# A change to a kernel

A Trainium2 kernel in raw Bass. Each change is traced through the code before it is run; then its result is given, and at the end why.

## The inputs

From the reference program:

~~~python
D_MODEL = 1024
BATCH = 1
SEQ = 512
DEPTH = 2
N_META = 16
EPS = 1e-6
A_HEADS = 4
A_WIDTH = D_MODEL
A_HEAD_DIM = A_WIDTH // A_HEADS
A_CHUNK = 64
B_WIDTH = D_MODEL
B_BLOCKS = 8
B_BLOCK_DIM = B_WIDTH // B_BLOCKS
B_CONV = 4
LRU_C = 8.0
C_HEADS = D_MODEL // 128
C_QK_DIM = D_MODEL // (2 * C_HEADS)
C_V_DIM = 2 * C_QK_DIM
ROT_DIM = C_QK_DIM // 4
ROPE_THETA = 500000.0
Q_BLOCK = 128
D_FF = 4 * D_MODEL
N_AB = (DEPTH + 1) // 2
N_C = DEPTH // 2
AB_SPLITS = [A_WIDTH, A_WIDTH, A_WIDTH, A_WIDTH, A_HEADS, A_HEADS, B_WIDTH, B_WIDTH]
AB_IN = sum(AB_SPLITS)
C_SPLITS = [C_HEADS * 2 * C_QK_DIM, C_HEADS * 2 * C_QK_DIM, C_HEADS * C_V_DIM]
C_IN = sum(C_SPLITS)
HEAD_DIM = 64
N_EVEN = (DEPTH + 1) // 2
N_ODD = DEPTH // 2
NORM_EPS = 1e-6
D_FF_2 = ((8 * D_MODEL // 3 + 255) // 256) * 256
POOL_WINDOWS = (2, 4, 8, 16)
POOL_GROUPS = len(POOL_WINDOWS)
POOL_WIDTH = D_MODEL // 4
POOL_GC = POOL_WIDTH // POOL_GROUPS
ATTN_Q_HEADS = (3 * D_MODEL // 4) // HEAD_DIM
def setup_inputs(seed=0):
    out = dict(first_inputs(seed))
    for name, value in second_inputs(seed + 1).items():
        if name != "x":
            out[name + "_2"] = value
    return out
def setup_inputs(seed=0):
    import zlib
    import numpy as np
    out = dict(_drawn_inputs(seed))
    spreads = {}
    factors = {'lru_b_r': 64.0,
     'lru_b_i': 52.262,
     'ev_sink_2': 8.0,
     'cv_dw_b_2': 6.577,
     'cv_ln_g_2': 4.577,
     'cv_ln_b_2': 26.56,
     'ssm_conv_b_2': 3.775,
     'ssm_D_2': 10.31,
     'ssm_norm_w_2': 5.222}
    for name, (base, spread) in spreads.items():
        noise = np.random.default_rng([zlib.crc32(name.encode()), seed]).standard_normal(out[name].shape)
        drawn = base * np.exp(spread * noise) if base else spread * noise
        out[name] = jnp.asarray(drawn.astype(out[name].dtype))
    for name, factor in factors.items():
        out[name] = (out[name] * factor).astype(out[name].dtype)
    return out
~~~

## The kernel

This version passes the check below. Parts that the changes do not touch are left out, as marked.

~~~python
import math
from contextlib import ExitStack
import numpy as np
import concourse.bass as bass
from concourse import mybir
P = 128
D = 1024
DT = D // P
META = 16
SEQ = 512
# ... lines 11 to 16 stand in the diff
ROT1, THETA1 = C_QK // 4, 500000.0
LAMBDA_INIT = 0.8 - 0.6 * math.exp(-0.3)
FF1_PARTS = [8, 8, 8, 8]
# ... lines 20 to 22 left out
HD = 64
# ... lines 24 to 27 left out
SSM_HEADS, SSM_GROUPS = 16, 4
EPS = 1e-6
BIG = 1e30
CHUNKS = {}
def _plan():
    n = 0
    def take(name, count):
# ... lines 35 to 41 stand in the diff
        take(f"mlp0_up{p}", f)
        take(f"mlp0_down{p}", 8)
    for name, count in (("cq", 8), ("ck", 8), ("cv", 8), ("c_out", 8)):
        take(name, count)
    for p, f in enumerate(FF1_PARTS):
# ... lines 47 to 53 left out
    for name, count in (("eu", 2), ("ek", 2), ("ev", 2), ("eq", 6), ("e_out", 8)):
# ... lines 55 to 57 left out
    for name, count in (("ga", 4), ("gb", 4), ("dt", 1), ("xbc", 16), ("z", 8), ("o_out_g", 8), ("o_out_y", 8)):
# ... lines 59 to 63 left out
VEC = {}
def _vecs():
    n = 0
    for name, cols in (("norm_mix", 16), ("norm_mlp", 16), ("norm_final", 8), ("mlstm_norm", 8), ("conv_w", 32),
                       ("conv_b", 8), ("b_r", 8), ("b_i", 8), ("lam", 8), ("subln", 1), ("norm_w_2", 96),
                       ("pool_scale", 2), ("dw_w", 4 * CONV_K), ("dw_b", 4), ("ln_g", 4), ("ln_b", 4),
                       ("sconv_w", 64), ("sconv_b", 16), ("ssm_d", 8), ("ssm_norm", 8), ("i_bias", 1),
                       ("f_bias", 1), ("a_log", 32), ("dt_bias", 32), ("sink", 12), ("c_lambda", 256)):
        VEC[name] = n
# ... lines 73 to 84 left out
def build(nc, xT, weights, vecs, mats, lru_w, pool_w, rope1, rope2, pool_inv, out):
    f32, f32r = mybir.dt.float32, mybir.dt.float32r
    ALU, ACT, AX = mybir.AluOpType, mybir.ActivationFunctionType, mybir.AxisListType
    tt, stt, ts = nc.vector.tensor_tensor, nc.vector.scalar_tensor_tensor, nc.vector.tensor_scalar
    mm = nc.tensor.matmul
    ctx = ExitStack()
    with ctx:
# ... lines 92 to 99 left out
        YH, YL = sb("y_hi", [P, DT, T1], f32r), sb("y_lo", [P, DT, T1], f32r)
# ... lines 101 to 104 left out
        ident = sb("ident", [P, P])
        MATS = sb("mats", [P, 8, P])
        mask_ge, mask_le, rot1, rot2 = (MATS[:, i, :] for i in range(4))
        dup = [MATS[:, 4 + i, :] for i in range(2)]
        rot_dup = [MATS[:, 6 + i, :] for i in range(2)]
        ones = sb("ones", [P, P])
        V = sb("vecs_sb", [P, VEC["end"]])
        PW = sb("pool_w_sb", [P, 2, P])
        ROPE = sb("rope_sb", [P, 2, T1])
        SM = sb("small", [P, 64])
        ident_b, mask_b = sb("ident_bf16", [P, P], mybir.dt.bfloat16), sb("mask_bf16", [P, P], mybir.dt.bfloat16)
        C_SUM = sb("c_sums", [P, 34])
        COL = sb("columns", [P, 144])
        RS, ACC = sb("scale", [P, T1]), sb("square_sum", [P, T1])
        ar_at = nc.sbuf_base
        AR = sb("arena", [P, 35 * T1])
# ... lines 121 to 125 left out
        mask_gb = sb("mask_ge_bf16", [P, P], mybir.dt.bfloat16)
        def area(at, tiles, width=T1):
            return AR[:, at * T1:at * T1 + tiles * width].rearrange("p (f t) -> p f t", t=width)
        G = ctx.enter_context(nc.psum_tensor("psum", [P, 8, 512], f32))
        GF = G[:, :, :].rearrange("p b n -> p (b n)")
# ... lines 131 to 136 left out
        def vec(name, i=0, rows=P):
            return V[0:rows, VEC[name] + i:VEC[name] + i + 1]
# ... lines 139 to 143 left out
        tile_done, psum_free = sem("tile_done"), sem("psum_free")
# ... lines 145 to 152 left out
        h_ready, h_high, h_low = sem("h_ready"), sem("h_high"), sem("h_low")
        silu_done = sem("silu_done")
        ones_ready = sem("ones_ready")
# ... lines 156 to 163 stand in the diff
            "e_pt", "e_ptc", "e_ptd", "e_pv", "e_o", "e_ot", "inv_loaded",
            "o_dt", "o_ab", "o_tr", "o_ft", "o_cv", "o_si", "o_xt", "o_xc", "o_cb", "o_cc", "o_xs", "o_of", "o_oe", "o_bc",
            "o_gp", "o_w", "o_m", "o_y", "o_yd", "o_z", "o_g", "o_gc", "o_mu", "o_xm", "o_sl")}
# ... lines 167 to 171 left out
        def acc(n, c):
            s = (n + c) % slots(n)
            return G[:, 2 * s:2 * s + 2, 0:T1 // 2] if is1(n) else G[:, s:s + 1, 0:T2]
        def toks(ap, n):
            return ap.rearrange("p (a t) -> p a t", a=2 if is1(n) else 1)
        def width(n):
            return T1 if is1(n) else T2
        def fours(eng, count, step, peel=False, start=0):
            full = count // 4
# ... lines 181 to 199 left out
        def pieces(c0, c1):
            return [(a, b) for a, b in ((c0, min(c1, 512)), (max(c0, 512), c1)) if a < b]
# ... lines 202 to 278 left out
        def product(pe, n, count, hi, lo, kt=8, start=0, follow=False, parts=None):
# ... lines 280 to 304 left out
        def act_idle(act, n, count, start=0):
            def step(i, c):
                if n + c + 2 + 4 * (i if isinstance(i, int) else 0) < N_CHUNKS:
                    split_high(act, n + 2, i, c)
            fours(act, count, step, peel=(n + count + 2 > N_CHUNKS), start=start)
# ... lines 310 to 318 left out
        def take_scaled(dve, n, count, dst, offset=0):
            w = width(n)
            take(dve, n, count, lambda ps, i, c: tt(toks(dst[:, 4 * i + c, offset:offset + w], n), ps,
                                                    toks(RS[:, 0:w], n), ALU.mult))
# ... lines 323 to 412 left out
        def root_dve(dve, name, w, scale=1.0):
# ... lines 414 to 850 left out
        def ffn_act(act, i):
            first_act(act, f"f{i}", CHUNKS[f"ffn{i}_up0"])
            for p, f in enumerate(FF2_PARTS):
                n = CHUNKS[f"ffn{i}_up{p}"]
                def work(j, c):
                    act.wait_ge(psum_free, 4 * j + n + c + 1 + 4)
# ... lines 857 to 859 left out
                    else:
                        nc.scalar.activation(YH[:, 2 * j + c // 2, 0:T2], SCR[:, c // 2, 0:T2],
                                             ACT.Copy).then_inc(h_high, 1)
# ... lines 863 to 872 left out
        def ffn_dve(dve, i):
            first_dve(dve, f"f{i}", CHUNKS[f"ffn{i}_up0"])
            for p, f in enumerate(FF2_PARTS):
                n, (s, _) = CHUNKS[f"ffn{i}_up{p}"], SPLIT_AT[f"ffn{i}_{p}"]
                u = i * sum(FF2_PARTS) + sum(FF2_PARTS[:p])
                def step(j, c):
                    if c % 2:
                        dve.wait_ge(silu_done, 2 * j + u + c // 2 + 1)
                    dve.wait_ge(tile_done, 4 * j + n + c + 1)
                    if c % 2 == 0:
                        tt(SCR[:, 2 + c // 2, 0:T2], acc(n, c)[:, 0, :], RS[:, 0:T2], ALU.mult).then_inc(psum_free, 1)
                        return
                    tt(SCR[:, c // 2, 0:T2], acc(n, c)[:, 0, :], SCR[:, 2 + c // 2, 0:T2],
                       ALU.mult).then_inc(psum_free, 1)
                    dve.drain()
                    dve.wait_ge(h_high, 2 * j + s + c // 2 + 1)
                    tt(YL[:, 2 * j + c // 2, 0:T2], SCR[:, c // 2, 0:T2], YH[:, 2 * j + c // 2, 0:T2],
                       ALU.subtract).then_inc(h_low, 1)
                fours(dve, 2 * f, step)
                if p == 0:
                    take_scaled(dve, CHUNKS[f"ffn{i}_down{p}"], 8, YF)
                elif p < len(FF2_PARTS) - 1:
                    take_scaled_add(dve, CHUNKS[f"ffn{i}_down{p}"], 8, YF, T2)
            def finish(ps, f, c):
                tt(ps, ps, RS[:, c], ALU.mult)
                dve.drain()
                return tt(YF[:, f, c], YF[:, f, c], ps, ALU.add)
# ... lines 900 to 910 stand in the diff
            dve.drain()
            ts(out, w, 1.0 / 15, None, ALU.mult)
            dve.drain()
# ... lines 914 to 919 stand in the diff
            dve.drain()
        XB = AR[:, 0:DT * (T1 + 3)].rearrange("p (f t) -> p f t", t=T1 + 3)
        XC, GATE = area(9, 2), area(11, 8)
        LRU_W = AR[:, 19 * T1:19 * T1 + 16 * P].rearrange("p (f m) -> p f m", m=P)
        RG, IG, AE, TH, UU, VV = (area(23 + i, 1)[:, 0, :] for i in range(6))
        DECAY = SM[:, 0:8]
        MQ, MK = area(11, 8), area(0, 8)
        def lru_act(act):
            nc.scalar.activation(SM[:, 8:16], V[:, VEC["lam"]:VEC["lam"] + 8], ACT.Abs)
            act.drain()
            nc.scalar.activation(SM[:, 16:24], SM[:, 8:16], ACT.Exp, scale=-1.0).then_inc(st["lru_sp"], 1)
            act_idle(act, CHUNKS["xb"], 8, start=1)
            def step(i, c):
                split_high(act, CHUNKS["gate"] + 2, i, c)
                act.wait_ge(psum_free, 4 * i + CHUNKS["gate"] + c + 1 + 4)
# ... lines 935 to 938 left out
            for f in range(DT):
# ... lines 940 to 943 left out
                nc.scalar.activation(IG, GF[:, 3072:3072 + T1], ACT.Sigmoid,
                                     bias=vec("b_i", f)).then_inc(st["lru_sg"], 1)
                act.drain()
                nc.scalar.activation(AE, RG, ACT.Exp, scale=DECAY[:, f:f + 1])
                nc.scalar.activation(TH, RG, ACT.Tanh, scale=DECAY[:, f:f + 1]).then_inc(st["lru_ex"], 1)
                nc.scalar.activation(SM[:, 62:63], ones[:, 0:1], ACT.Sqrt)
                act.wait_ge(st["lru_v"], f + 1)
                nc.scalar.activation(VV, UU, ACT.Sqrt, scale=-1.0).then_inc(st["lru_sq"], 1)
                split_high(act, CHUNKS["qk"] + 2, f // 2, 2 * (f % 2))
                act.wait_ge(h_ready, READY_AT["lru"] + f + 1)
                nc.scalar.activation(XH[:, f, :], SCR[:, 2 + f % 2, :], ACT.Copy).then_inc(h_high, 1)
# ... lines 955 to 972 left out
        def lru_dve(dve):
# ... lines 974 to 982 left out
            ts(DECAY, SM[:, 8:16], -LRU_C, None, ALU.mult).then_inc(st["lru_sp"], 1)
# ... lines 984 to 992 left out
            def projected(f, c):
                n = CHUNKS["qk"] + 2 * f + c
                dve.wait_ge(tile_done, n + 1)
                tt(toks((MQ, MK)[c][:, f, :], n), acc(n, 0), toks(RS[:, :], n), ALU.mult).then_inc(psum_free, 1)
            for f in range(DT):
# ... lines 998 to 1004 left out
                stt(UU, UU, 1.0, TH, ALU.add, ALU.mult).then_inc(st["lru_v"], 1)
# ... lines 1006 to 1018 left out
                tt(XL[:, f, :], SCR[:, 2 + f % 2, :], XH[:, f, :], ALU.subtract).then_inc(h_low, 1)
                projected(f, 1)
        def tail(j):
            return min(P, T1 - P * j)
        N_TT = (T1 + P - 1) // P
# ... lines 1024 to 1135 stand in the diff
                nc.scalar.activation(MK[:, 4 * i + c, :], MK[:, 4 * i + c, :], ACT.Sigmoid).then_inc(st["ml_og"], 1)
            fours(act, 8, step)
            act.wait_ge(st["ml_gate"], 1)
            heads_act(act, "mh", MQ, A_HEADS, 2, 0, 0, YH, T1,
# ... lines 1140 to 1190 stand in the diff
            for f in range(DT):
                last = tt(MQ[:, f, :], MQ[:, f, :], MK[:, f, :], ALU.mult)
            last.then_inc(st["ml_gate"], 1)
            heads_dve(dve, "mh", MQ, A_HEADS, 2, A_DIM, gains("mlstm_norm", 0), 0, 0, YH, YL, T1,
# ... lines 1195 to 1203 left out
        NEGM = [SM[:, 44 + 2 * i:46 + 2 * i] for i in range(2)]
        SUM0, SUM1 = C_SUM[:, 0:32], [C_SUM[:, 32 + i:33 + i] for i in range(2)]
        QT = T2 // P
        C_UNITS = [(h, i) for h in range(C_HEADS) for i in range(QT)]
        T_BANK, O_BANK = 6, 7
        C_SS, C_DEV, C_ROOT = (COL[:, 32 * i:32 * i + 32] for i in range(3))
# ... lines 1210 to 1217 left out
        def score_parts(n, c):
# ... lines 1219 to 1223 left out
            bank = 2 * (uses[c] % 3)
# ... lines 1225 to 1229 left out
        def rot_pe(pe, f):
            src = (QA, KA)[f // DT]
            pe.wait_ge(psum_free, CHUNKS["cq"] + f + 1 + 4)
# ... lines 1233 to 1259 left out
        def diff_pe(pe):
# ... lines 1261 to 1275 left out
            def scores(n):
                h, i = C_UNITS[n]
                t0 = META + P * i
                held = score_pairs(n)[-1] - 3
                if held >= 0:
                    pe.wait_ge(st["c_e"], unit_of_pair(held) + 1)
                for a in range(len(score_parts(n, 0))):
                    for c in range(2):
                        bank, k0, k1 = score_parts(n, c)[a]
                        rows = slice(C_QK * c, C_QK * c + C_QK)
                        mm(G[:, bank, 0:k1 - k0], QA[rows, h, t0:t0 + P], KA[rows, h, k0:k1], start=True, stop=k1 <= t0)
                for c in range(2):
                    bank, k0, _ = score_parts(n, c)[-1]
                    last = mm(G[:, bank, t0 - k0:t0 - k0 + P], ident_b[:, :], mask_b[:, :], start=False, stop=True)
                last.then_inc(st["c_s"], 1)
            def values(n):
                h, i = C_UNITS[n]
                pe.wait_ge(st["c_ptc"], transposed(n))
                if i == 0 and h:
                    pe.wait_ge(st["c_o"], h)
                out = G[:, O_BANK, P * i:P * i + P]
                mm(out, PT_META[:, P * i:P * i + P], VT_META[0:META, P * h:P * h + P], start=True, stop=False)
                for b in range(i + 1):
                    last = mm(out, PT[:, b, P * i:P * i + P], VT[:, b, P * h:P * h + P], start=False, stop=(b == i))
                if i == QT - 1:
                    last.then_inc(st["c_pv"], 1)
# ... lines 1302 to 1333 left out
        def diff_act(act):
# ... lines 1335 to 1381 left out
            def scaled(h):
                for i in range(2):
                    last = nc.scalar.activation(QA[:, h, P * i:P * i + P], QA[:, h, P * i:P * i + P], ACT.Copy,
                                                scale=C_ROOT[:, QT * h + i:QT * h + i + 1])
                last.then_inc(st["c_onl"], 1)
# ... lines 1387 to 1393 left out
        def diff_dve(dve):
# ... lines 1395 to 1416 left out
            def maxima(n):
                dve.wait_ge(st["c_s"], n + 1)
                h, i = C_UNITS[n]
                if i < 3:
                    bank = score_parts(n, 0)[0][0]
# ... lines 1422 to 1452 left out
            stt(C_DEV, C_SS, 1.0 / C_V, SUM0, ALU.mult, ALU.add).then_inc(st["c_dev"], 1)
# ... lines 1454 to 1457 left out
            def scaled(h):
                o = QA[:, h, 2 * P:4 * P].rearrange("p (j m) -> p j m", m=P)
                r = C_ROOT[:, QT * h + 2:QT * h + 4].rearrange("p (j m) -> p j m", m=1)
                tt(o, o, r.broadcast_to([P, 2, P]), ALU.mult).then_inc(st["c_onh"], 1)
            scaled(0)
            for h in range(C_HEADS):
# ... lines 1464 to 1466 left out
                stt(YL[:, h, 0:T2], G[:, h % 4, :], GAIN_C, YH[:, h, 0:T2], ALU.mult, ALU.subtract).then_inc(h_low, 1)
# ... lines 1468 to 1482 left out
        E_RAW = [AR[:, 33 * T1 + 2 * i:33 * T1 + 2 * i + 2] for i in range(2)]
        E_NEG, E_SUM, E_SINK, E_REC = (AR[:, 33 * T1 + 16 + 48 * i:33 * T1 + 64 + 48 * i] for i in range(4))
        NSINK = AR[:, 33 * T1 + 208:33 * T1 + 208 + Q_HEADS]
        NB = T2 // P
        E_PAIRS = Q_HEADS // 2
        E_UNITS = [(p, n) for p in range(E_PAIRS) for n in range(NB)]
        E_RING = (CHUNKS["eq"] + 2) // 2 % 2
        def band(n):
            return max(0, n - 1), min(NB - 1, n + 1)
        def band_width(n):
            return P * (band(n)[1] - band(n)[0] + 1)
        def copied(eng, u):
            if u >= 0:
                eng.wait_ge(st["e_ptd" if E_UNITS[u][1] in (1, 2) else "e_ptc"], 2 * (u // 4) + (1, 1, 2, 2)[u % 4])
        def score_bank(u):
            return 2 * ((u + E_RING) % 2)
        def even_pe(pe):
            first_halves(pe, "even", CHUNKS["eu"])
            def keys(f):
                pe.wait_ge(psum_free, CHUNKS["ek"] + f + 1 + 4)
# ... lines 1503 to 1507 left out
            def values_rows(f):
                pe.wait_ge(psum_free, CHUNKS["ev"] + f + 1 + 4)
# ... lines 1510 to 1512 left out
            def rotated(f):
                pe.wait_ge(psum_free, CHUNKS["eq"] + f + 1 + 4)
# ... lines 1515 to 1519 left out
            def scores(u):
                p, n = E_UNITS[u]
                b0, b1 = band(n)
                w = band_width(n)
                if u >= 2:
                    pe.wait_ge(st["e_e"], u - 1)
                else:
                    pe.wait_ge(psum_free, CHUNKS["eq"] + 4 + 2 * u + 4)
                if n == 0:
                    pe.wait_ge(st["e_rope"], p + 1)
                for c in range(2):
                    rows = slice(HD * c, HD * c + HD)
                    mm(G[:, score_bank(u) + c, 0:w], EQ[rows, p, P * n:P * n + P],
                       KD[rows, (2 * p + c) // GROUP, P * b0:P * b1 + P], start=True, stop=False)
# ... lines 1534 to 1551 left out
            def values(u):
                p, n = E_UNITS[u]
                b0, b1 = band(n)
                copied(pe, u)
                if n == 0:
                    if p >= 2:
                        pe.wait_ge(h_low, SPLIT_AT["e_attn"][0] + p - 1)
                    else:
                        pe.wait_ge(h_ready, READY_AT["e_pool"] + 1 + p)
                for c in range(2):
                    kv = (2 * p + c) // GROUP
                    for b in range(b0, b1 + 1):
                        last = mm(G[:, 6 + p % 2, P * n + HD * c:P * n + HD * c + HD],
                                  EPT[u % 2][:, c, P * (b - b0):P * (b - b0) + P], EVT[:, b, HD * kv:HD * kv + HD],
                                  start=(b == b0), stop=(b == b1))
                if n == NB - 1:
                    last.then_inc(st["e_pv"], 1)
# ... lines 1569 to 1605 left out
        def even_act(act):
# ... lines 1607 to 1620 left out
            def exponents(u):
# ... lines 1622 to 1626 left out
                for c in range(2):
                    at = 2 * u + c
                    last = nc.scalar.activation(EP[u % 2][:, c, 0:w], G[:, score_bank(u) + c, 0:w], ACT.Exp,
                                                bias=E_NEG[:, at:at + 1], scale=HD ** -0.5, accum_out=E_SUM[:, at:at + 1])
# ... lines 1631 to 1663 left out
            def turned(n, cos, sin):
                dve.wait_ge(tile_done, n + 1)
                tt(cos, acc(n, 0)[:, 0, :], E_COS, ALU.mult)
                tt(sin, acc(n, 0)[:, 0, :], E_SIN, ALU.mult).then_inc(psum_free, 1)
# ... lines 1668 to 1758 left out
        NDH = 2 * SSM_HEADS
        DTC, DTE, DTZ, DTW = (columns(128 * i, 4, NDH) for i in range(4))
        LDT, SE, COLB = (columns(512 + 128 * i, 4, NDH) for i in range(3))
        CS, OF, RK = columns(896, 3, 4, SSM_HEADS), columns(1088, 3, 2, SSM_HEADS), columns(1184, 3, NDH)
# ... lines 1763 to 1782 left out
        HG = SSM_HEADS // SSM_GROUPS
# ... lines 1784 to 1832 left out
            def scores(g):
                pe.wait_ge(st["o_si"], 16 + 1)
                for j in range(NB):
                    use = 7 * g + j
                    if use == 0:
                        pe.wait_ge(st["o_dt"], 5)
                        pe.wait_ge(st["o_xc"], DT)
                    if j >= 2:
                        pe.wait_ge(st["o_cc"], NB * g + j - 1)
                    elif g:
                        pe.wait_ge(st["o_oe"], 3 * g - 1 + j)
                    mm(G[:, ring(use), :], XBC[:, 8 + g, P * j:P * j + P], XBC[:, 12 + g, 0:T2], start=True,
                       stop=True).then_inc(st["o_cb"], 1)
# ... lines 1846 to 1859 left out
            def decays(h):
                if h == 0:
                    pe.wait_ge(psum_free, CHUNKS["z"] + 8 + 4)
                if h >= 2:
                    pe.wait_ge(st["o_w"], h - 1)
                for a, m in enumerate((mask_gb, mask_b)):
                    bank = 2 * (h % 2) + a
                    mm(G[:, bank, :], SELB[0:96, SSM_HEADS * a + h:SSM_HEADS * a + h + 1].broadcast_to([96, P]), SRB[0:96, :],
                       start=True, stop=False)
                    last = mm(G[:, bank, :].rearrange("p (j m) -> p j m", m=P), ident_b[:, :],
                              m[:, :].rearrange("p (j m) -> p j m", j=1).broadcast_to([P, NB, P]), start=False, stop=True)
                last.then_inc(st["o_bc"], 1)
# ... lines 1872 to 1977 left out
            def decays(h):
                act.wait_ge(st["o_bc"], h + 1)
                if h >= 2:
                    act.wait_ge(st["o_m"], h - 1)
                w = W[h % 2]
                for a in range(2):
                    for j in range(NB):
                        last = nc.scalar.activation(w[:, a, j, :], G[:, 2 * (h % 2) + a, P * j:P * j + P], ACT.Exp,
                                                    bias=COLB[:, j, SSM_HEADS * a + h:SSM_HEADS * a + h + 1])
                last.then_inc(st["o_w"], 1)
# ... lines 1988 to 2297 left out
def _chunks(w, k0, kt, columns):
    m = len(columns) * P if isinstance(columns, list) else columns.stop - columns.start
    if isinstance(columns, list):
        cols = np.concatenate([np.arange(c, c + P) for c in columns])
        part = w[k0:k0 + kt * P][:, cols]
    else:
        part = w[k0:k0 + kt * P, columns]
    nt = (m + P - 1) // P
    full = np.zeros((DT * P, nt * P), w.dtype)
    full[0:kt * P, 0:m] = part
    return full.reshape(DT, P, nt, P).transpose(2, 1, 0, 3).reshape(nt, P, DT * P)
def pack_weights(x):
    out = np.zeros((N_CHUNKS, P, DT * P), np.float32)
    def put(name, *args):
# ... lines 2312 to 2322 stand in the diff
        at = 0
        for p, f in enumerate(FF1_PARTS):
            put(f"mlp{l}_up{p}", x["mlp_w1"][l], 0, 8, slice(at * P, (at + f) * P))
            put(f"mlp{l}_down{p}", x["mlp_w2"][l], at * P, f, slice(0, D))
# ... lines 2327 to 2350 left out
def pack_vectors(x):
    v = np.zeros((P, VEC["end"]), np.float32)
    def put(name, a):
        a = np.asarray(a).reshape(-1, P).T
        v[:, VEC[name]:VEC[name] + a.shape[1]] = a
    for name, key in (("norm_mix", "norm_mix"), ("norm_mlp", "norm_mlp"), ("norm_final", "norm_final"),
                      ("mlstm_norm", "mlstm_norm"), ("conv_w", "lru_conv_w"), ("conv_b", "lru_conv_b"),
                      ("b_r", "lru_b_r"), ("b_i", "lru_b_i"), ("lam", "lru_lambda"), ("subln", "c_subln"),
                      ("norm_w_2", "norm_w_2"), ("pool_scale", "ev_pool_scale_2"), ("dw_w", "cv_dw_w_2"),
                      ("dw_b", "cv_dw_b_2"), ("ln_g", "cv_ln_g_2"), ("ln_b", "cv_ln_b_2"),
                      ("sconv_w", "ssm_conv_w_2"), ("sconv_b", "ssm_conv_b_2"), ("ssm_norm", "ssm_norm_w_2")):
# ... lines 2362 to 2368 stand in the diff
    v[:, VEC["c_lambda"]:VEC["c_lambda"] + 256] = x["c_lambda"][0].reshape(-1)
    return v
def constants():
    m = np.zeros((9, P, P), np.float32)
    r, c = np.arange(P)[:, None], np.arange(P)[None, :]
    m[0] = np.eye(P)
# ... lines 2375 to 2390 left out
    def tables(t, rot, theta, inv=None):
# ... lines 2392 to 2400 left out
        for base in (0, 64):
            for part in range(2):
                rows = slice(base + part * half, base + (part + 1) * half)
# ... lines 2404 to 2408 left out
    for g, w in enumerate(POOL_W):
        count = np.clip(t + w - w // 2, 0, T2) - np.clip(t - w // 2, 0, T2)
# ... lines 2411 to 2423 left out
def kernel(**inputs):
# ... lines 2425 to 2428 left out
    args = [nc.dram_tensor(k, a.shape, mybir.dt.from_np(a.dtype), kind="ExternalInput").ap() for k, a in data.items()]
# ... lines 2430 to 2433 left out
~~~

## The check

Each version is built for the chip and then run in the instruction-level simulator with its race detector on. The run must end, and the outputs must be finite and agree with the reference within bounds. A version can fail by a data race, a semaphore race, a deadlock, NaN or inf, wrong values, a read of memory that it has not written, or a refusal by the build. The simulator fills memory that was never written with NaN and refuses most reads of bytes that still belong to an earlier tile.

## Change 1, to the kernel above

~~~diff
--- before.py
+++ after.py
@@ -11,6 +11,7 @@
 T1 = META + SEQ
 T2 = SEQ
 A_HEADS, A_DIM = 4, 256
+F_ROW = 32
 CONV1 = 4
 LRU_C = 8.0
 C_HEADS, C_QK, C_V = 8, 64, 128
@@ -35,7 +36,7 @@
         nonlocal n
         CHUNKS[name] = n
         n += count
-    for name, count in (("xb", 8), ("gate", 8), ("qk", 16), ("gi", 1), ("gf", 1), ("v", 8),
+    for name, count in (("xb", 8), ("gate", 8), ("qk", 16), ("gif", 1), ("v", 8),
                         ("o", 8), ("out_lru", 8), ("out_mlstm", 8)):
         take(name, count)
     for p, f in enumerate(FF1_PARTS):
@@ -156,8 +157,8 @@
         out_done = sem("out_done")
         st = {k: sem(k) for k in (
             "lru_w", "lru_sp", "lru_xc", "lru_ps", "lru_sg", "lru_ex", "lru_v", "lru_sq", "lru_h", "lru_ge",
-            "ml_gate", "ml_abs", "ml_m", "ml_em", "ml_tr", "ml_col", "ml_vt", "ml_vc", "ml_bc", "ml_bcc",
-            "ml_s", "ml_dg", "ml_d", "ml_p", "ml_pv", "ml_h", "ml_sig", "ml_rc", "ml_og",
+            "ml_gate", "ml_abs", "ml_m", "ml_em", "ml_tr", "ml_col", "ml_vt", "ml_vc", "ml_bc", "ml_bk",
+            "ml_s", "ml_o", "ml_d", "ml_p", "ml_pv", "ml_h", "ml_gx", "ml_rc", "ml_og",
             "c_lam", "c_lex", "c_mask", "c_rot", "c_rope", "c_vt", "c_vc", "c_s", "c_mx", "c_e", "c_pd", "c_pt",
             "c_ptc", "c_pv", "c_o", "c_ss", "c_dev", "c_sq", "c_root", "c_onl", "c_onh", "c_ot",
             "e_pool", "e_pm", "e_dup", "e_kd", "e_rot", "e_rope", "e_vt", "e_vc", "e_mask", "e_s", "e_mx", "e_e", "e_sk",
@@ -900,11 +901,13 @@
             dve.drain()
             close_dve(dve, f"f{i}p", finish, YF, gains("norm_w_2", FFN_NORM[i] + 1), 0.5)
         FFN_NORM = [0, 4, 6, 10]
-        def log1p(dve, out, e, z, w):
+        def log1p(dve, out, e, z, w, between=None):
             ts(z, e, 2.0, None, ALU.add)
             dve.drain()
             nc.vector.reciprocal(w, z)
             dve.drain()
+            if between:
+                between(0)
             tt(z, e, w, ALU.mult)
             dve.drain()
             tt(w, z, z, ALU.mult)
@@ -914,6 +917,8 @@
             for k in (13, 11, 9, 7, 5, 3):
                 stt(out, out, 1.0 / k, w, ALU.add, ALU.mult)
                 dve.drain()
+                if between and k == 9:
+                    between(1)
             stt(out, out, 1.0, z, ALU.add, ALU.mult)
             dve.drain()
             ts(out, out, 2.0, None, ALU.mult)
@@ -1024,112 +1029,161 @@
         QA, KA, VF = area(0, 8), area(8, 8), area(26, 8)
         VT = AR[:, 16 * T1:16 * T1 + 4 * D].rearrange("p (j m) -> p j m", m=D)
         VT_META = AR[:, 24 * T1:24 * T1 + D]
-        def vt_pe(pe, done, copied, n_end, v):
-            pe.wait_ge(psum_free, n_end + 4)
-            for f in range(DT):
+        VW = A_DIM + 1
+        MVT = AR[:, 19 * T1:19 * T1 + 4 * A_HEADS * VW].rearrange("p (j h m) -> p j h m", h=A_HEADS, m=VW)
+        MVT_REST = AR[:, 8 * T1:8 * T1 + A_HEADS * VW].rearrange("p (h m) -> p h m", m=VW)
+        MV = [area(27 + i, 1)[:, 0, :] for i in range(2)]
+        GI, RE, RBS, RL, EMR = (area(i, 1)[0:A_HEADS, 0, :] for i in (29, 31, 34, 10, 33))
+        GX, FE, FZ, FW, FL, FB = (area(i, 1)[F_ROW:F_ROW + A_HEADS, 0, :] for i in (30, 31, 32, 33, 10, 34))
+        NMR = ACC[0:A_HEADS, :]
+        ACOL = SM[:, 0:8 * N_TT]
+        DM, PM = ([area(a + i, 1)[:, 0, 0:512] for i in range(2)] for a in (29, 31))
+        HO = [AR[:, 33 * T1 + 264 * i:33 * T1 + 264 * i + A_DIM] for i in range(2)]
+        FLOOR = [SM[:, 48 + i:49 + i] for i in range(2)]
+        ML_UNITS = [(h, i) for h in range(A_HEADS) for i in (3, 4, 2, 0, 1)]
+        N_UNITS = len(ML_UNITS)
+        def decay_col(h, j, r=P):
+            return ACOL[0:r, 8 * j + h:8 * j + h + 1]
+        def v_rows(h, j):
+            return MVT[:, j, h, :] if j < 4 else MVT_REST[0:META, h, :]
+        def mlstm_pe(pe):
+            product(pe, CHUNKS["gif"], 1, YH, YL, follow=True)
+            def turned(f):
+                pe.wait_ge(psum_free, CHUNKS["v"] + f + 1 + 4)
                 if f >= 2:
-                    pe.wait_ge(copied, f - 1)
+                    pe.wait_ge(st["ml_vc"], f - 1)
                 bank = 2048 + 1024 * (f % 2)
                 last = None
                 for j in range(N_TT):
                     last = nc.tensor.transpose(GF[0:tail(j), bank + P * j:bank + P * j + P],
-                                               v[:, f, P * j:P * j + tail(j)], ident[:, :])
-                last.then_inc(done, 1)
-        def vt_act(act, done, copied, vt, rest):
+                                               MV[f % 2][:, P * j:P * j + tail(j)], ident[:, :])
+                last.then_inc(st["ml_vt"], 1)
             for f in range(DT):
-                bank = 2048 + 1024 * (f % 2)
-                act.wait_ge(done, f + 1)
-                nc.scalar.activation(vt[:, 0:4, P * f:P * f + P],
-                                     GF[:, bank:bank + 512].rearrange("p (j m) -> p j m", m=P), ACT.Copy)
-                nc.scalar.activation(rest[0:META, P * f:P * f + P], GF[0:META, bank + 512:bank + 640],
-                                     ACT.Copy).then_inc(copied, 1)
-        MV = area(27, 8)
-        MVT = AR[:, 19 * T1:19 * T1 + 4 * D].rearrange("p (j m) -> p j m", m=D)
-        MVT_REST = AR[:, 8 * T1:8 * T1 + D]
-        GI, GX, RE, RZ, RW, RL, RB = (area(i, 1)[0:A_HEADS, 0, :] for i in (19, 20, 21, 22, 23, 10, 24))
-        NMR, EMR = ACC[0:A_HEADS, :], area(33, 1)[0:A_HEADS, 0, :]
-        NMB, EMB, DM, PM0, RC, PM1, RC2 = (area(i, 1)[:, 0, :] for i in (10, 27, 28, 29, 30, 31, 32))
-        ACOL = SM[:, 0:20]
-        def mlstm_pe(pe):
-            for s, count in (("gi", 1), ("gf", 1), ("v", 8)):
-                product(pe, CHUNKS[s], count, YH, YL, follow=True)
+                product(pe, CHUNKS["v"] + f, 1, YH, YL, follow=True)
+                if f == 1:
+                    pe.wait_ge(st["lru_sg"], DT)
+                if 0 < f < DT - 1:
+                    turned(f - 1)
             pe.wait_ge(st["ml_m"], 1)
-            pe.wait_ge(st["lru_sg"], DT)
+            pe.wait_ge(st["ml_em"], 1)
+            pe.wait_ge(st["ml_vc"], DT - 2)
             last = None
             for j in range(N_TT):
-                last = nc.tensor.transpose(GF[0:tail(j), 2048 + 4 * j:2048 + 4 * j + 4],
-                                           GI[:, P * j:P * j + tail(j)], ident[0:A_HEADS, 0:A_HEADS])
+                for c, row in enumerate((GI, EMR)):
+                    last = nc.tensor.transpose(G[0:tail(j), 7, 64 + 8 * j + 4 * c:64 + 8 * j + 4 * c + 4],
+                                               row[:, P * j:P * j + tail(j)], ident[0:A_HEADS, 0:A_HEADS])
             last.then_inc(st["ml_tr"], 1)
+            turned(DT - 2)
             pe.wait_ge(st["ml_col"], 1)
-            vt_pe(pe, st["ml_vt"], st["ml_vc"], CHUNKS["v"] + 8, MV)
-            pe.wait_ge(st["ml_em"], 1)
+            turned(DT - 1)
+            def spread_rows(n):
+                h, i = ML_UNITS[n]
+                w = tail(i)
+                if n >= 2:
+                    pe.wait_ge(st["ml_d"], n - 1)
+                for c in ([0, w] if i else [w]):
+                    mm(G[:, 2 + n % 2, c:c + w], ident[0:A_HEADS, h:h + 1].broadcast_to([A_HEADS, P]),
+                       NMR[:, P * i:P * i + w], start=True, stop=(c == 0))
+                mm(G[:, 2 + n % 2, w:2 * w], ident_b[:, :], mask_gb[:, 0:w], start=False,
+                   stop=True).then_inc(st["ml_bc"], 1)
+            def scores(n):
+                h, i = ML_UNITS[n]
+                w = tail(i)
+                if n >= 2:
+                    pe.wait_ge(st["ml_p"], n - 1)
+                for j in range(i + 1):
+                    r = tail(j)
+                    for e in range(2):
+                        last = mm(G[0:r, n % 2, w * j:w * j + w], MK[:, 2 * h + e, P * j:P * j + r],
+                                  MQ[:, 2 * h + e, P * i:P * i + w], start=(e == 0), stop=(e == 1))
+                last.then_inc(st["ml_s"], 1)
+            def values(n):
+                h, i = ML_UNITS[n]
+                w = tail(i)
+                pe.wait_ge(st["ml_p"], n + 1)
+                if n >= 2:
+                    pe.wait_ge(st["ml_o"], n - 1)
+                for j in range(i + 1):
+                    last = mm(G[0:w, 4 + n % 2, 0:VW], PM[n % 2][0:tail(j), w * j:w * j + w], v_rows(h, j),
+                              start=(j == 0), stop=(j == i))
+                last.then_inc(st["ml_pv"], 1)
+            def back(n):
+                w = tail(ML_UNITS[n][1])
+                pe.wait_ge(st["ml_o"], n + 1)
+                if n >= 2:
+                    pe.wait_ge(st["ml_h"], n - 1)
+                for e in range(2):
+                    last = nc.tensor.transpose(G[:, 6 + n % 2, P * e:P * e + w], HO[n % 2][0:w, P * e:P * e + P],
+                                               ident[0:w, 0:w])
+                last.then_inc(st["ml_bk"], 1)
+            pe.wait_ge(psum_free, CHUNKS["v"] + 8 + 4)
+            spread_rows(0)
+            spread_rows(1)
+            scores(0)
             pe.wait_ge(st["ml_vc"], DT)
-            for h in range(A_HEADS):
-                if h:
-                    pe.wait_ge(st["ml_sig"], h)
-                last = None
-                for row, bank in ((NMR, 0), (EMR, 1024)):
-                    for a, b in pieces(0, T1):
-                        last = mm(GF[:, bank + a:bank + b], ident[0:A_HEADS, h:h + 1].broadcast_to([A_HEADS, P]),
-                                  row[:, a:b], start=True, stop=True)
-                last.then_inc(st["ml_bc"], 1)
-                for j in range(N_TT):
-                    s, r = N_TT * h + j, tail(j)
-                    if j == 0:
-                        pe.wait_ge(st["ml_bcc"], h + 1)
-                    else:
-                        pe.wait_ge(st["ml_p"], s)
-                    for a, b in pieces(P * j, T1):
-                        for e in range(2):
-                            last = mm(GF[0:r, a:b], MK[:, 2 * h + e, P * j:P * j + r], MQ[:, 2 * h + e, a:b],
-                                      start=(e == 0), stop=(e == 1))
-                    last.then_inc(st["ml_s"], 1)
-                    pe.wait_ge(st["ml_p"], s + 1)
-                    p = (PM0, PM1)[s % 2]
-                    if h and j == 0:
-                        pe.wait_ge(st["ml_h"], h)
-                    for a, b in pieces(P * j, T1):
-                        end = (3 if b <= 512 else 4)
-                        for e in range(2):
-                            v = MVT[:, j, :] if j < 4 else MVT_REST
-                            mm(GF[:, 2048 + 1024 * e + a:2048 + 1024 * e + b],
-                               v[0:r, (2 * h + e) * P:(2 * h + e + 1) * P], p[0:r, a:b],
-                               start=(j == 0), stop=(j == end))
-                        last = mm(GF[:, 1024 + a:1024 + b], ones[0:r, :], p[0:r, a:b],
-                                  start=(j == 0), stop=(j == end))
-                last.then_inc(st["ml_pv"], 1)
-            pe.wait_ge(st["ml_h"], A_HEADS)
-            product(pe, CHUNKS["o"], 8, YH, YL)
+            for n in range(N_UNITS):
+                if n + 2 < N_UNITS:
+                    spread_rows(n + 2)
+                if n + 1 < N_UNITS:
+                    scores(n + 1)
+                values(n)
+                if n:
+                    back(n - 1)
+            product(pe, CHUNKS["o"], 1, YH, YL, follow=True)
+            back(N_UNITS - 1)
+            for f in range(1, 4):
+                product(pe, CHUNKS["o"] + f, 1, YH, YL, follow=True)
+            product(pe, CHUNKS["o"] + 4, 4, YH, YL, follow=True)
             heads_pe(pe, A_HEADS, 2, 0, 0, T1,
                      lambda k: product(pe, CHUNKS["out_lru"] + 2 * k, 2, XH, XL, follow=k > 0))
             product(pe, CHUNKS["out_mlstm"], 8, YH, YL, parts=SPLIT_AT["mh"][0])
         def mlstm_act(act):
-            act_idle(act, CHUNKS["gi"], 1)
-            act_idle(act, CHUNKS["gf"], 1)
-            act.wait_ge(psum_free, CHUNKS["gf"] + 1 + 4)
-            nc.scalar.activation(RE, GX, ACT.Abs)
+            act_idle(act, CHUNKS["gif"], 1)
+            act.wait_ge(st["ml_gx"], 1)
+            nc.scalar.activation(FE, GX, ACT.Abs)
             act.drain()
-            nc.scalar.activation(RE, RE, ACT.Exp, scale=-1.0).then_inc(st["ml_abs"], 1)
-            act_idle(act, CHUNKS["v"], 8)
-            vt_act(act, st["ml_vt"], st["ml_vc"], MVT, MVT_REST)
+            nc.scalar.activation(FE, FE, ACT.Exp, scale=-1.0).then_inc(st["ml_abs"], 1)
+            def turned(f):
+                bank = 2048 + 1024 * (f % 2)
+                cols = slice(P * (f % 2), P * (f % 2) + P)
+                act.wait_ge(st["ml_vt"], f + 1)
+                nc.scalar.activation(MVT[:, :, f // 2, cols],
+                                     GF[:, bank:bank + 512].rearrange("p (j m) -> p j m", m=P), ACT.Copy)
+                nc.scalar.activation(MVT_REST[0:META, f // 2, cols], GF[0:META, bank + 512:bank + 640],
+                                     ACT.Copy).then_inc(st["ml_vc"], 1)
+            for f in range(DT):
+                act_idle(act, CHUNKS["v"] + f, 1)
+                if 0 < f < DT - 1:
+                    turned(f - 1)
             act.wait_ge(st["ml_m"], 1)
             nc.scalar.activation(EMR, RL, ACT.Exp).then_inc(st["ml_em"], 1)
-            for h in range(A_HEADS):
-                act.wait_ge(st["ml_bc"], h + 1)
-                nc.scalar.activation(NMB, GF[:, 0:T1], ACT.Copy)
-                if h:
-                    act.wait_ge(st["ml_rc"], h)
-                nc.scalar.activation(EMB, GF[:, 1024:1024 + T1], ACT.Copy).then_inc(st["ml_bcc"], 1)
-                act.drain()
-                for j in range(N_TT):
-                    s, r, c0 = N_TT * h + j, tail(j), P * j
-                    a = ACOL[0:r, 4 * j + h:4 * j + h + 1]
-                    act.wait_ge(st["ml_dg"], s + 1)
-                    if c0 + r < T1:
-                        nc.scalar.activation(DM[0:r, c0 + r:T1], NMB[0:r, c0 + r:T1], ACT.Exp, bias=a)
-                    nc.scalar.activation(DM[0:r, c0:c0 + r], DM[0:r, c0:c0 + r], ACT.Exp).then_inc(st["ml_d"], 1)
-                act.wait_ge(st["ml_pv"], h + 1)
-                nc.scalar.activation(RC, GF[:, 1024:1024 + T1], ACT.Abs).then_inc(st["ml_sig"], 1)
+            turned(DT - 2)
+            turned(DT - 1)
+            def decays(n):
+                h, i = ML_UNITS[n]
+                w = tail(i)
+                act.wait_ge(st["ml_bc"], n + 1)
+                if n >= 2:
+                    act.wait_ge(st["ml_p"], n - 1)
+                for j in range(i):
+                    nc.scalar.activation(DM[n % 2][:, w * j:w * j + w], G[:, 2 + n % 2, 0:w], ACT.Exp,
+                                         bias=decay_col(h, j))
+                nc.scalar.activation(DM[n % 2][0:w, w * i:w * i + w], G[0:w, 2 + n % 2, w:2 * w], ACT.Exp,
+                                     bias=decay_col(h, i, w)).then_inc(st["ml_d"], 1)
+            def scaled(n):
+                w = tail(ML_UNITS[n][1])
+                act.wait_ge(st["ml_rc"], n + 1)
+                if n >= 2:
+                    act.wait_ge(st["ml_bk"], n - 1)
+                nc.scalar.activation(HO[n % 2][0:w, :], G[0:w, 4 + n % 2, 0:A_DIM], ACT.Copy,
+                                     scale=FLOOR[n % 2][0:w, :]).then_inc(st["ml_o"], 1)
+            act.wait_ge(st["ml_col"], 1)
+            decays(0)
+            decays(1)
+            for n in range(N_UNITS):
+                if n + 2 < N_UNITS:
+                    decays(n + 2)
+                scaled(n)
             def step(i, c):
                 split_high(act, CHUNKS["o"] + 2, i, c)
                 act.wait_ge(psum_free, 4 * i + CHUNKS["o"] + c + 1 + 4)
@@ -1140,51 +1194,90 @@
                       lambda k: act_idle(act, CHUNKS["out_lru"] + 2 * k - 2, 2))
             tail_act(act, CHUNKS["out_mlstm"], "mlp0", [H[:, f, :] for f in range(DT)], T1, True)
         def mlstm_dve(dve):
-            for s, row, bias in (("gi", GI, "i_bias"), ("gf", GX, "f_bias")):
-                dve.wait_ge(tile_done, CHUNKS[s] + 1)
-                tt(toks(row, 0), acc(CHUNKS[s], 0)[0:A_HEADS, :, :], toks(RS[0:A_HEADS, :], 0), ALU.mult)
-                dve.drain()
-                ts(row, row, vec(bias, 0, A_HEADS), None, ALU.add).then_inc(psum_free, 1)
+            n, rows = CHUNKS["gif"], slice(F_ROW, F_ROW + A_HEADS)
+            dve.drain()
+            dve.wait_ge(tile_done, n + 1)
+            tt(toks(GX, 0), acc(n, 0)[rows, :, :], toks(RS[rows, :], 0), ALU.mult)
+            tt(toks(GI, 0), acc(n, 0)[0:A_HEADS, :, :], toks(RS[0:A_HEADS, :], 0), ALU.mult).then_inc(psum_free, 1)
+            dve.drain()
+            ts(GX, GX, V[rows, VEC["f_bias"]:VEC["f_bias"] + 1], None, ALU.add).then_inc(st["ml_gx"], 1)
+            ts(GI, GI, vec("i_bias", 0, A_HEADS), None, ALU.add)
+            nc.vector.memset(MVT[:, :, :, A_DIM:VW], 1.0)
+            nc.vector.memset(MVT_REST[0:META, :, A_DIM:VW], 1.0)
+            nc.vector.tensor_copy(ident_b[:, :], ident[:, :])
+            nc.vector.tensor_copy(mask_gb[:, :], mask_ge)
+            def value(f):
+                c = CHUNKS["v"] + f
+                if f >= 2:
+                    dve.wait_ge(st["ml_vt"], f - 1)
+                dve.wait_ge(tile_done, c + 1)
+                tt(toks(MV[f % 2], 0), acc(c, 0), toks(RS[:, :], 0), ALU.mult).then_inc(psum_free, 1)
             dve.wait_ge(st["ml_abs"], 1)
             dve.drain()
-            log1p(dve, RL, RE, RZ, RW)
-            take_scaled(dve, CHUNKS["v"], 2, MV)
-            stt(RL, GX, 0.0, RL, ALU.min, ALU.subtract)
-            dve.drain()
-            nc.vector.tensor_tensor_scan(RB, ones[0:A_HEADS, 0:1].broadcast_to([A_HEADS, T1]), RL, 0.0,
-                                         ALU.mult, ALU.add)
-            dve.drain()
-            tt(GI, GI, RB, ALU.subtract)
+            log1p(dve, FL, FE, FZ, FW, value)
+            stt(FL, GX, 0.0, FL, ALU.min, ALU.subtract)
+            dve.drain()
+            nc.vector.tensor_tensor_scan(FB, ones[rows, 0:1].broadcast_to([A_HEADS, T1]), FL, 0.0, ALU.mult, ALU.add)
+            dve.drain()
+            nc.vector.tensor_copy(RBS, FB)
+            dve.drain()
+            value(2)
+            tt(GI, GI, RBS, ALU.subtract)
             dve.drain()
             nc.vector.tensor_tensor_scan(RE, GI, GI, 0.0, ALU.max, ALU.max)
             dve.drain()
-            tt(RL, RB, RE, ALU.add)
+            tt(RL, RBS, RE, ALU.add)
             ts(NMR, RE, -1.0, None, ALU.mult)
             dve.drain()
             ts(RL, RL, -1.0, 88.0, ALU.mult, ALU.min).then_inc(st["ml_m"], 1)
-            take_scaled(dve, CHUNKS["v"] + 2, 6, MV[:, 2:8, :])
+            for f in range(3, DT):
+                value(f)
             dve.wait_ge(st["ml_tr"], 1)
-            nc.vector.tensor_copy(ACOL[:, 0:16], GF[:, 2048:2064])
-            nc.vector.tensor_copy(ACOL[0:META, 16:20], GF[0:META, 2064:2068]).then_inc(st["ml_col"], 1)
-            for h in range(A_HEADS):
-                dve.wait_ge(st["ml_bcc"], h + 1)
-                for j in range(N_TT):
-                    s, r, c0 = N_TT * h + j, tail(j), P * j
-                    dve.drain()
-                    stt(DM[0:r, c0:c0 + r], NMB[0:r, c0:c0 + r], ACOL[0:r, 4 * j + h:4 * j + h + 1],
-                        mask_ge[0:r, 0:r], ALU.add, ALU.add).then_inc(st["ml_dg"], 1)
-                    dve.wait_ge(st["ml_d"], s + 1)
-                    dve.wait_ge(st["ml_s"], s + 1)
-                    stt((PM0, PM1)[s % 2][0:r, c0:T1], GF[0:r, c0:T1], A_DIM ** -0.5, DM[0:r, c0:T1],
-                        ALU.mult, ALU.mult).then_inc(st["ml_p"], 1)
-                dve.wait_ge(st["ml_sig"], h + 1)
-                tt(RC, RC, EMB, ALU.max).then_inc(st["ml_rc"], 1)
-                dve.drain()
-                nc.vector.reciprocal(RC2, RC)
-                dve.drain()
-                for e in range(2):
-                    last = tt(MQ[:, 2 * h + e, :], GF[:, 2048 + 1024 * e:2048 + 1024 * e + T1], RC2, ALU.mult)
-                last.then_inc(st["ml_h"], 1)
+            w = 8 * (N_TT - 1)
+            nc.vector.tensor_copy(ACOL[:, 0:w], G[:, 7, 64:64 + w])
+            nc.vector.tensor_copy(ACOL[0:META, w:w + 8], G[0:META, 7, 64 + w:72 + w]).then_inc(st["ml_col"], 1)
+            def weighted(n):
+                h, i = ML_UNITS[n]
+                w, full = tail(i), min(i + 1, 4)
+                dve.wait_ge(st["ml_d"], n + 1)
+                dve.wait_ge(st["ml_s"], n + 1)
+                if n >= 2:
+                    dve.wait_ge(st["ml_pv"], n - 1)
+                last = stt(PM[n % 2][:, 0:w * full], G[:, n % 2, 0:w * full], A_DIM ** -0.5, DM[n % 2][:, 0:w * full],
+                           ALU.mult, ALU.mult)
+                if i == 4:
+                    last = stt(PM[n % 2][0:w, 4 * w:5 * w], G[0:w, n % 2, 4 * w:5 * w], A_DIM ** -0.5,
+                               DM[n % 2][0:w, 4 * w:5 * w], ALU.mult, ALU.mult)
+                last.then_inc(st["ml_p"], 1)
+            def shares(n):
+                h, i = ML_UNITS[n]
+                w = tail(i)
+                dve.wait_ge(st["ml_pv"], n + 1)
+                if n >= 2:
+                    dve.wait_ge(st["ml_o"], n - 1)
+                total = G[0:w, 4 + n % 2, A_DIM:VW]
+                ts(FLOOR[n % 2][0:w, :], total, -1.0, None, ALU.mult)
+                dve.drain()
+                stt(FLOOR[n % 2][0:w, :], total, ACOL[0:w, 8 * i + 4 + h:8 * i + 5 + h], FLOOR[n % 2][0:w, :],
+                    ALU.max, ALU.max)
+                dve.drain()
+                nc.vector.reciprocal(FLOOR[n % 2][0:w, :], FLOOR[n % 2][0:w, :]).then_inc(st["ml_rc"], 1)
+            def taken(n):
+                h, i = ML_UNITS[n]
+                w = tail(i)
+                dve.wait_ge(st["ml_bk"], n + 1)
+                nc.vector.tensor_copy(MQ[:, 2 * h:2 * h + 2, P * i:P * i + w],
+                                      G[:, 6 + n % 2, 0:2 * P].rearrange("p (e t) -> p e t", e=2)[:, :, 0:w]
+                                      ).then_inc(st["ml_h"], 1)
+            dve.drain()
+            weighted(0)
+            for n in range(N_UNITS):
+                if n + 1 < N_UNITS:
+                    weighted(n + 1)
+                shares(n)
+                if n:
+                    taken(n - 1)
+            taken(N_UNITS - 1)
             take_scaled(dve, CHUNKS["o"], 8, MK)
             dve.drain()
             dve.wait_ge(st["ml_og"], DT)
@@ -2312,11 +2405,13 @@
         c = _chunks(*args)
         out[CHUNKS[name]:CHUNKS[name] + len(c)] = c
     w = x["ab_w_in"][0]
-    out[CHUNKS["qk"]:CHUNKS["gi"]:2] = _chunks(w, 0, 8, slice(0, 1024))
-    out[CHUNKS["qk"] + 1:CHUNKS["gi"]:2] = _chunks(w, 0, 8, slice(1024, 2048))
-    for name, a, b in (("v", 2048, 3072), ("o", 3072, 4096), ("gi", 4096, 4100),
-                       ("gf", 4100, 4104), ("xb", 4104, 5128), ("gate", 5128, 6152)):
+    out[CHUNKS["qk"]:CHUNKS["gif"]:2] = _chunks(w, 0, 8, slice(0, 1024))
+    out[CHUNKS["qk"] + 1:CHUNKS["gif"]:2] = _chunks(w, 0, 8, slice(1024, 2048))
+    for name, a, b in (("v", 2048, 3072), ("o", 3072, 4096), ("xb", 4104, 5128), ("gate", 5128, 6152)):
         put(name, w, 0, 8, slice(a, b))
+    gates = np.zeros((D, P), np.float32)
+    gates[:, 0:A_HEADS], gates[:, F_ROW:F_ROW + A_HEADS] = w[:, 4096:4100], w[:, 4100:4104]
+    put("gif", gates, 0, 8, slice(0, P))
     put("out_mlstm", x["ab_w_out"][0], 0, 8, slice(0, D))
     put("out_lru", x["ab_w_out"][0], D, 8, slice(0, D))
     for l in range(2):
@@ -2362,7 +2457,7 @@
         put(name, x[key])
     put("ssm_d", np.repeat(x["ssm_D_2"][0], HD))
     v[0:A_HEADS, VEC["i_bias"]] = x["ab_if_bias"][0, 0:A_HEADS]
-    v[0:A_HEADS, VEC["f_bias"]] = x["ab_if_bias"][0, A_HEADS:]
+    v[F_ROW:F_ROW + A_HEADS, VEC["f_bias"]] = x["ab_if_bias"][0, A_HEADS:]
     v[:, VEC["a_log"]:VEC["a_log"] + 32] = x["ssm_A_log_2"][0].reshape(-1)
     v[:, VEC["dt_bias"]:VEC["dt_bias"] + 32] = x["ssm_dt_bias_2"][0].reshape(-1)
     v[:, VEC["sink"]:VEC["sink"] + Q_HEADS] = x["ev_sink_2"][0]
~~~

### Trace

1. The diff, in order.
 - `F_ROW = 32` is new.
 - `("gi", 1), ("gf", 1)` becomes `("gif", 1)`, so every later chunk number falls by one.
 - Semaphores: `ml_bcc`, `ml_dg`, `ml_sig` become `ml_bk`, `ml_o`, `ml_gx`.
 - `log1p` gains `between`.
 - The arena map changes: MVT at 19, MVT_REST at 8, MV 27-28, rows 10 and 29-34, DM 29-30, PM 31-32, HO 33. ACOL is SM[:, 0:40], FLOOR is SM 48-49.
 - PE, ACT and DVE mLSTM bodies become 20 units, with scores in banks 0/1, spread rows 2/3, values 4/5, back transposes 6/7.
 - Host packing puts the f gate and its bias at row 32.

2. Arena.
 - MVT is 4*4*257 = 4112 floats, against 8*528 = 4224 up to area 27.
 - MVT_REST is 1028 floats, below 1056, so it ends before area 10.
 - RL/FL, EMR/FW and RBS/FB share areas on partitions 0:4 and 32:36 and do not overlap.
 - HO takes area 33 only after `ml_rc`, which follows the transposes of EMR through `ml_tr` and `ml_col`.
 - ACOL covers DECAY, but its copy waits `ml_tr`, which needs `ml_em`, and ACT raises that after its LRU work. Closed.

3. Gate rows. GX, its PSUM rows and RS all start at 32. FB is copied to RBS at partition 0, with drains on both sides, before `tt(GI, GI, RBS...)`. The packed weights fill columns 0:4 and 32:36, and the bias is in rows 32:36. The operands of each operation share a quadrant. Closed.

4. V path. Could `value(2)` block?
 - It waits `ml_vt` 1. PE gives that after `v+1` and `psum_free >= v+0+1+4`, raised by `value(0)`, which precedes it.
 - `value(7)` waits `ml_vt` 6, given by turned(5) at f=6.
 - `ml_m` is raised before values 3-7, and PE waits on it only after product 7, so no cycle.
 - The small transposes write bank 7, columns 64:104, after `ml_vc` 6. turned(7), which also writes bank 7, waits `ml_col`.

5. V products against turned banks. Chunk v+1 is 34. With four slots it would lie in banks 4-5, which turned(0) overwrites. `slots` is left out. The LRU code reads `GF[:, 3072:...]` while qk chunks run, which fits two slots in banks 0-3 there. If that range covers `v`, the access is separate. This stays unproved.

6. Unit pipeline, n=0, 1, 2, 19.
 - scores(2) waits `ml_p` 1, for bank 0 read by weighted(0).
 - spread_rows(2) waits `ml_d` 1.
 - values(2) waits `ml_o` 1, and scaled(0) follows shares(0) through `ml_rc`.
 - back(2) waits `ml_h` 1; decays(2) `ml_p` 1; weighted(2) `ml_pv` 1; scaled(2) `ml_bk` 1; shares(2) `ml_o` 1. Each covers the last reader of the reused buffer.
 - Cycle test at n=2: DVE weighted(3) needs `ml_d` 4 and `ml_s` 4. PE spread_rows(3) comes in trip 1 and scores(3) early in trip 2, needing only `ml_p` 2. ACT decays(3) needs `ml_p` 2. It advances.
 - At n=19 values(19) waits `ml_p` 20, back(19) waits `ml_o` 20 and `ml_h` 18.

7. Unit values.
 - For i=3, 4*128 = 512 columns fill a bank. For i=4, 5*16 = 80, with the last block on 16 rows.
 - In spread_rows the second `start=True` clears the bits of the bank but not the data, as the Trainium skill's PSUM page states. The mask matmul then adds on columns w:2w, whose bits were just set. For i=0 only those columns are read.
 - Column 256 of v_rows is 1.0, so the total is the row sum. FLOOR is max(|total|, exp term), then its reciprocal.
 - MQ tile (h,i) is overwritten only after unit n read it. Closed.

8. The `o` products. The removed `pe.wait_ge(st["ml_h"], A_HEADS)` leaves chunk 41 in banks 2-3 under either slot count. decays(19) has finished there, because `ml_p` 20 implies it. With four slots chunk 43 would write banks 6-7 with no printed wait for taken(19). With two slots it stays in banks 0-3. `slots` is left out, so this is open.

9. Renumbering. Which code holds fixed banks tied to chunk numbers? `E_RING = (CHUNKS["eq"] + 2) // 2 % 2` and `score_bank(u) = 2 * ((u + E_RING) % 2)`. The division by two treats chunks eq+2 and eq+3 as one aligned bank pair, which is true only for even eq.
 - Before: 66 chunks to the end of out_mlstm, 64 for mlp0, 32 for the c group. mlp1 is presumably 64 more, and an ffn block adds `2*f` ups and 8 downs, all even. eu, ek and ev add 6. So eq was even, by count 0 mod 4. Lines 47-53 are left out.
 - After: eq is 3 mod 4, and odd in any case if it was even.

10. The even-layer scores with eq = 4k+3.
 - E_RING = (4k+5)//2 % 2 = 0, so scores(0) writes banks 0 and 1.
 - `acc` for T2 puts chunk n in bank n % 4, taking four slots: eq+1 bank 0, eq+2 bank 1, eq+3 bank 2, eq+4 bank 3, eq+5 = 4k+8 bank 0.
 - scores(0) waits `CHUNKS["eq"] + 4 + 0 + 4`, which proves consumption only through eq+3. Chunk eq+5 may still sit in bank 0, read by `turned` on DVE as `acc(n, 0)`.
 - Before the change eq+4 and eq+5 lay in banks 0 and 1 and scores(0) wrote 2 and 3, with scores(1) waiting for eq+5. The staggered wait then matched the ring.

11. Does another wait close it? `e_rope >= 1` covers head pair 0 only. `rotated(5)` would wait for eq+5 if issued before scores(0), but the issue order is left out. The ring and the `2 * u` term make sense only if scores(0) may run with eq+5 outstanding. PE writing bank 0 while DVE reads it is then an unordered access, and the PSUM page also makes it a bank collision.

12. Later chunks. `dt` adds one and restores even numbering afterwards. `ring` of the SSM part is left out, and its decays wait for all of z. The first product group after a two-slot range also shifts by one, with its waits left out.

13. Weighing. The new mLSTM pipeline holds on its printed waits, apart from the slot count. The strongest fault is the odd chunk number under `E_RING`, where PE can overwrite bank 0 before DVE reads chunk eq+5. That would be reported as a data race before values are compared. The hidden issue order of `rotated` could still cover it, so the forecast is a race with moderate confidence.

Verdict before the run: it fails with a data race (chance of passing: 40 in 100).

### Result

The version failed with a data race.

~~~text
PsumBankConflict: PSUM bank conflict (core 0): DVE READ(psum) and the earlier PE WRITE(psum) both use PSUM bank 0, partitions 0-31, and nothing orders them: the earlier instruction is PE instruction #12258 and engine DVE is only synchronized with PE instructions through #12254.
Prior Instruction I-23669 :  PE Matmult out=[dt.float32@psum_set+128:[[4096, 128], [1, 128]]] in=[dt.bfloat16@mask_bf16_set:[[128, 128], [1, 128]], dt.bfloat16@ident_bf16_set:[[128, 128], [1, 128]]] start_tensor_calc=False stop_tensor_calc=True tile_size=(128, 128) tile_position=(0, 0) 
Current Instruction I-9018 : DVE TensorTensor wait:S[tile_done]>=305 out=[dt.float32@y_space_50_set+4752:[[8448, 128], [1, 512]]] in=[dt.float32@psum_set:[[4096, 128], [1, 512]], dt.float32@y_space_50_set+3168:[[8448, 128], [1, 512]]] op=AluOpType.mult 
~~~

## Trying a fix

Steps 9 to 11 found this. `tile_done` 305 is likely chunk 304, `eq`+5, with `eq` at 299; DVE reads it in bank 0 while PE #12258 writes scores' mask there. A second, zero `gif` chunk restores even numbering for every later bank assumption.

~~~diff
--- before.py
+++ after.py
@@ -37,5 +37,5 @@
         CHUNKS[name] = n
         n += count
-    for name, count in (("xb", 8), ("gate", 8), ("qk", 16), ("gif", 1), ("v", 8),
+    for name, count in (("xb", 8), ("gate", 8), ("qk", 16), ("gif", 2), ("v", 8),
                         ("o", 8), ("out_lru", 8), ("out_mlstm", 8)):
         take(name, count)
@@ -1048,5 +1048,5 @@
             return MVT[:, j, h, :] if j < 4 else MVT_REST[0:META, h, :]
         def mlstm_pe(pe):
-            product(pe, CHUNKS["gif"], 1, YH, YL, follow=True)
+            product(pe, CHUNKS["gif"], 2, YH, YL, follow=True)
             def turned(f):
                 pe.wait_ge(psum_free, CHUNKS["v"] + f + 1 + 4)
@@ -1139,5 +1139,5 @@
             product(pe, CHUNKS["out_mlstm"], 8, YH, YL, parts=SPLIT_AT["mh"][0])
         def mlstm_act(act):
-            act_idle(act, CHUNKS["gif"], 1)
+            act_idle(act, CHUNKS["gif"], 2)
             act.wait_ge(st["ml_gx"], 1)
             nc.scalar.activation(FE, GX, ACT.Abs)
@@ -1202,5 +1202,6 @@
             dve.drain()
             ts(GX, GX, V[rows, VEC["f_bias"]:VEC["f_bias"] + 1], None, ALU.add).then_inc(st["ml_gx"], 1)
-            ts(GI, GI, vec("i_bias", 0, A_HEADS), None, ALU.add)
+            dve.wait_ge(tile_done, n + 2)
+            ts(GI, GI, vec("i_bias", 0, A_HEADS), None, ALU.add).then_inc(psum_free, 1)
             nc.vector.memset(MVT[:, :, :, A_DIM:VW], 1.0)
             nc.vector.memset(MVT_REST[0:META, :, A_DIM:VW], 1.0)
~~~

From `v` on, every chunk regains the number it had before the change, so `eq` is even and the scores ring matches its staggered wait. The zero chunk is split, multiplied and released once each, so the counts agree. The new risk is the `v` and `o` products swapping slots beside the new pipeline; `o` now starts in banks 0 and 1, whose last reader `ml_p` 20 covers. Left-out code of `product` remains a modest risk. Chance of passing: 87 in 100.

The patched version passed the check.

The run confirms that restoring the old chunk numbers removes the fault, though not on a chip. It is a cure. The gates again take two chunks and products, part of the change given up; `E_RING` and the `scores` wait were another place to mend, and they still hold only for an even `eq`. "restores even numbering for every later bank assumption" is false: `dt` takes one chunk, so its number and the number just after it cannot both be even. "`o` now starts in banks 0 and 1" guesses at the left-out `slots`.

## Why change 1 failed

The deciding rule is the Trainium skill's PSUM page: two engines in one bank and quadrant need an order. Before the change `eq` was 300, so the ring was 1. scores(0) took banks 2 and 3, and its wait of 308 proved chunk 303 consumed. That alignment protected the same lines. On a chip this can collide or overwrite the unread projection, so harm is real; not run there.

The trace in hindsight. The forecast before the run was right. Steps 9 and 10 decided it, and the message bears out their chunk number.

Step 3 is false in "The operands of each operation share a quadrant": `nc.vector.tensor_copy(RBS, FB)` reads from partition 32 and writes from 0. The other printed vector operations on the gate rows keep their operands in one quadrant.

Step 9's parity rested on left-out counts, which the message confirms. Step 11's doubt about the order of `rotated` is settled: nothing ordered the pair. Steps 5 and 8 rested on the left-out `slots`. The patched version moves `v` and `o` to 34 and 42, so its pass does not test 33 and 41. Step 12 also rested on left-out lines.

To carry over. When a change alters the number of chunks, recompute every hand-written PSUM bank choice and wait derived from a later chunk's number, for its new remainder modulo the slots, and check that each wait covers the last reader of the bank chosen.
